# A change to a kernel

A Trainium2 kernel in Tile. Each change is traced through the code before it is run; then its result is given, and at the end why.

## The inputs

From the reference program:

~~~python
D_MODEL = 1024
BATCH = 1
SEQ = 2048
DEPTH = 1
DEC_BATCH = 8
DEC_SEQ = 16
PAST_LEN = 128
CHUNK = 64
GDN_HEADS = 4
GDN_HEAD_DIM = 128
GDN_WIDTH = GDN_HEADS * GDN_HEAD_DIM
SC_WIDTH = D_MODEL - GDN_WIDTH
GDN_CONV = 4
SC_CONV = 3
D_FF = -(-8 * D_MODEL // (3 * 256)) * 256
EPS = 1e-6
OFF_QKV = 3 * GDN_WIDTH
OFF_Z = OFF_QKV + GDN_WIDTH
OFF_B = OFF_Z + GDN_HEADS
OFF_A = OFF_B + GDN_HEADS
OFF_SB = OFF_A + SC_WIDTH
OFF_SC = OFF_SB + SC_WIDTH
IN_DIM = OFF_SC + SC_WIDTH
kernel_name = 'hybrid_gdn_shortconv_stream_step'
_drawn_inputs = setup_inputs
def setup_inputs(seed: int = 0) -> dict:
    key = jax.random.key(seed)
    ks = jax.random.split(key, 24)
    f32 = jnp.float32
    def nrm(k, shape, scale):
        return jax.random.normal(k, shape, f32) * scale
    def gain(k, shape):
        return 1.0 + 0.02 * jax.random.normal(k, shape, f32)
    dt = jnp.exp(jax.random.uniform(ks[9], (DEPTH, GDN_HEADS), f32, np.log(1e-3), np.log(1e-1)))
    return {
        'x_prompt': nrm(ks[0], (BATCH, SEQ, D_MODEL), 1.0),
        'x_sample': nrm(ks[1], (DEC_BATCH, DEC_SEQ, D_MODEL), 1.0),
        'cache_gdn_conv': nrm(ks[2], (DEPTH, DEC_BATCH, GDN_CONV - 1, 3 * GDN_WIDTH), 1.0),
        'state_gdn': nrm(ks[3], (DEPTH, DEC_BATCH, GDN_HEADS, GDN_HEAD_DIM, GDN_HEAD_DIM), 0.05),
        'cache_sc_conv': nrm(ks[4], (DEPTH, DEC_BATCH, SC_CONV - 1, SC_WIDTH), 1.0),
        'norm_mix_pre': gain(ks[5], (DEPTH, D_MODEL)),
        'w_in': nrm(ks[6], (DEPTH, D_MODEL, IN_DIM), D_MODEL ** -0.5),
        'conv_qkv_w': nrm(ks[7], (DEPTH, GDN_CONV, 3 * GDN_WIDTH), GDN_CONV ** -0.5),
        'a_log': jnp.log(jax.random.uniform(ks[8], (DEPTH, GDN_HEADS), f32, 1.0, 16.0)),
        'dt_bias': dt + jnp.log(-jnp.expm1(-dt)),
        'gdn_norm_w': gain(ks[10], (DEPTH, GDN_HEAD_DIM)),
        'conv_sc_w': nrm(ks[11], (DEPTH, SC_CONV, SC_WIDTH), SC_CONV ** -0.5),
        'w_o': nrm(ks[12], (DEPTH, D_MODEL, D_MODEL), D_MODEL ** -0.5),
        'norm_mix_post': gain(ks[13], (DEPTH, D_MODEL)),
        'norm_ffn_pre': gain(ks[14], (DEPTH, D_MODEL)),
        'w_gate': nrm(ks[15], (DEPTH, D_MODEL, D_FF), D_MODEL ** -0.5),
        'w_up': nrm(ks[16], (DEPTH, D_MODEL, D_FF), D_MODEL ** -0.5),
        'w_down': nrm(ks[17], (DEPTH, D_FF, D_MODEL), D_FF ** -0.5),
        'norm_ffn_post': gain(ks[18], (DEPTH, D_MODEL)),
    }
def setup_inputs(seed=0):
    import zlib
    import numpy as np
    out = dict(_drawn_inputs(seed))
    spreads = {}
    factors = {'gdn_norm_w': 5.744, 'norm_mix_post': 3.327, 'norm_ffn_pre': 3.429, 'norm_ffn_post': 5.037}
    for name, (base, spread) in spreads.items():
        noise = np.random.default_rng([zlib.crc32(name.encode()), seed]).standard_normal(out[name].shape)
        drawn = base * np.exp(spread * noise) if base else spread * noise
        out[name] = __import__('jax').numpy.asarray(drawn.astype(out[name].dtype))
    for name, factor in factors.items():
        out[name] = (out[name] * factor).astype(out[name].dtype)
    return out
~~~

## The kernel

This version passes the check below. Parts that the changes do not touch are left out, as marked.

~~~python
from contextlib import ExitStack
import numpy as np
import concourse.bass as bass
import concourse.tile as tile
from concourse import mybir
from concourse._compat import with_exitstack
F32 = mybir.dt.float32
F32R = mybir.dt.float32r
BF16 = mybir.dt.bfloat16
AF = mybir.ActivationFunctionType
ALU = mybir.AluOpType
PSUM = bass.MemoryType.PSUM
DRAM = bass.MemoryType.DRAM
P = 128
D = 1024
KD = D // P
# ... lines 17 to 19 left out
NT = 17
# ... lines 21 to 23 left out
EPS = 1e-6
NEG = -1.0e30
GROUPS = [[0, 1, 2, 3], [4, 5, 6, 7], [8, 9, 10], [11, 12, 16], [13, 14, 15]]
PLACE = {t: (gi, i) for gi, g in enumerate(GROUPS) for i, t in enumerate(g)}
MAXT = max(len(g) for g in GROUPS)
W1 = MAXT * P
WF = max(W1, 2 * P + NS * (LS + 3))
# ... lines 31 to 36 left out
PLAN = {0: (13, 19, 21, 25, 31, 34, 38, 51, (66, 68, 70), 75),
# ... lines 38 to 47 left out
NR, NKV, NACC = 3, 2, 3
# ... lines 49 to 59 left out
FCHUNKS = [range(0, 4), range(4, 8), range(8, 12), range(12, 16), range(16, 22)]
# ... lines 61 to 70 left out
    same = (i[:, None] // LS) == (i[None, :] // LS)
# ... lines 72 to 103 left out
):
    nc = tc.nc
    V, A, G, T = nc.vector, nc.scalar, nc.gpsimd, nc.tensor
    const = ctx.enter_context(tc.tile_pool(name="const", bufs=1))
# ... lines 108 to 126 left out
    neghalf = const.tile([P, 4 * MAXT], F32, name="neghalf")
    V.memset(neghalf, -0.5)
    def rstd(small, ss, n, scale, eps, tag):
        m = small.tile([P, n], F32, tag=tag[0] + "m", name=tag + "m")
        V.tensor_scalar(out=m, in0=ss, scalar1=scale, scalar2=eps, op0=ALU.mult, op1=ALU.add)
        r = small.tile([P, n], F32, tag=tag + "r", name=tag + "r")
        G.tensor_tensor(out=r, in0=m, in1=neghalf[:, :n], op=ALU.pow)
        return r
# ... lines 135 to 140 left out
    with ExitStack() as ph:
        psd = ps_p.enter_context(tc.tile_pool(name="psd", bufs=NPD, space=PSUM))
        pst = ps_p.enter_context(tc.tile_pool(name="pst", bufs=NPT, space=PSUM))
        gp = ph.enter_context(tc.tile_pool(name="gdn", bufs=1))
        wk = ph.enter_context(tc.tile_pool(name="wk", bufs=1))
        small = ph.enter_context(tc.tile_pool(name="small", bufs=2))
# ... lines 147 to 158 left out
        half = gp.tile([P, 4 * MAXT], F32, name="half")
# ... lines 160 to 169 left out
        cp = inner.enter_context(tc.tile_pool(name="cp", bufs=2))
# ... lines 171 to 206 left out
        def x_rows_load(tiles, i, nx):
            if not i:
                nx["ss"] = small.tile([P, 2 * MAXT], F32, tag="xss", name="xss")
                nx["hi"], nx["lo"], nx["xk"] = [], [], []
            nx["xt"] = []
            for q in range(2):
                xt = cp.tile([P, W1], F32, tag="x", name="xt")
# ... lines 214 to 216 left out
        def x_rows(i, nx):
            for q, xt in enumerate(nx["xt"]):
                acc = nx["ss"][:, q * MAXT + i:q * MAXT + i + 1]
                with tc.issue_after(mark["A"].ins):
                    A.activation(xt, xt, AF.Square, accum_out=acc)
        def x_factors(tiles, nx):
            n = len(tiles)
            ss = nx["ss"]
# ... lines 225 to 258 left out
                mark["rest"] = V.tensor_tensor(out=wl[:, c], in0=wr[:, c], in1=wh[:, c].bitcast(F32), op=ALU.subtract)
# ... lines 260 to 286 left out
        def flush(ins=None):
# ... lines 288 to 292 left out
        def conv_qkv(tiles, ci, ps, dst, rb):
# ... lines 294 to 297 left out
            acc = cp.tile([P, WF], F32, tag="acc", name="acc", bufs=NACC)
# ... lines 299 to 314 left out
            mark["V"] = taps(acc[:, :f], lambda d: R[:, d:d + f], w, 4)
            def silu():
                mark["A"] = A.activation(dst[:, :pc], acc[:, :pc], AF.Silu)
                if npr < n:
                    A.activation(sl(dst[:, pc:c]), segments(acc, pc, 0, 3 + LS)[:, :, 3:], AF.Silu)
            held_silu.append(silu)
            if rb is not None:
# ... lines 322 to 327 left out
        def sumsq(ps, n, ss, h):
            sq = cp.tile([P, W1], F32, tag="cs", name="sq")
            A.activation(sq[:, :n * P], ps[:, :n * P], AF.Square)
            V.tensor_reduce(out=ss[:, :4 * n].rearrange("p (t h) -> p h t", h=H)[:, h], in_=sq[:, :n * P].rearrange("p (t d) -> p t d", d=P),
                            axis=AX.X, op=ALU.add)
        def sm(nm, w=4 * MAXT):
            return small.tile([P, w], F32, tag=nm, name=nm)
        def finish_block(j, ps, g):
            tiles, n, rb = g["tiles"], g["n"], g["rb"]
# ... lines 337 to 339 left out
            if kind == "k":
                o = gp.tile([P, W1], F32, tag="kT", name="kT", bufs=H)
                conv_qkv(tiles, 4 + h, ps, o, rb)
                g["kT"].append(o)
# ... lines 344 to 348 left out
            if kind == "q":
                o = gp.tile([P, W1], F32, tag="qT", name="qT", bufs=H)
                conv_qkv(tiles, h, ps, o, rb)
                g["qT"].append(o)
# ... lines 353 to 356 left out
            if kind == "v":
                raw = cp.tile([P, W1], F32, tag="vraw", name="vraw", bufs=NKV)
                conv_qkv(tiles, 8 + h, ps, raw, rb)
                def later():
                    _, t3 = turned(raw, n)
                    for i in range(n):
                        A.activation(g["vt"][:, h, i], t3[:, i], AF.Copy, scale=g["rt"][:, 4 * i + h:4 * i + h + 1])
                return later
            if kind == "z":
                src = ps[:, :c]
                if rb is not None:
# ... lines 368 to 373 left out
            if kind == "C":
                g["cs"] = cs = cp.tile([P, W1], F32, tag="cs", name="cs")
                if rb is None:
# ... lines 377 to 379 left out
            if kind == "H":
                cs = g["cs"]
                g["acc"] = acc = cp.tile([P, WF], F32, tag="acc", name="acc", bufs=NACC)
                u = cp.tile([P, 3 + WF], F32, tag="R", name="u", bufs=NR)
                f = pc
                G.tensor_copy(u[:, 0:2], shist[:, h, :])
                V.tensor_mul(u[:, 2:2 + pc], cs[:, :pc], ps[:, :pc])
                G.tensor_copy(shist[:, h, :], u[:, pc:pc + 2])
# ... lines 388 to 393 left out
                mark["A"] = A.activation(acc[:, :f], u[:, 2:2 + f], AF.Copy, scale=w[:, 2:3])
                mark["V"] = taps(acc[:, :f], lambda d: u[:, d:d + f], w, 3)
            if kind == "B":
                acc = g["acc"]
                last = h == 3 and g["gi"] + 1 == len(GROUPS)
                yo = wk.tile([P, W1], F32, tag="ye", name="yo") if last else cp.tile([P, W1], F32, tag="cs", name="yo")
                V.tensor_mul(yo[:, :pc], acc[:, :pc], ps[:, :pc])
                if pc < c:
                    V.tensor_mul(v(yo), segments(acc, pc, 0, 2 + LS)[:, :, 2:], v(ps))
                if rb is not None:
                    V.tensor_mul(yo[:, :c], yo[:, :c], rb[:, :c])
                if last:
                    last_stores.append((mixs[g["gi"]][:, h, :], yo[:, :c]))
                else:
                    nc.scalar.dma_start(out=mixs[g["gi"]][:, h, :], in_=yo[:, :c])
        def gate_matmuls(hi, lo, n, ks=range(KD), ps=None):
            ps = ps or bank()
            for k in ks:
                for v in (hi, lo):
                    T.matmul(ps[:16, :n * P], wba[:, k, :], v[k][:, :n * P], start=(k == 0 and v is hi), stop=(k == KD - 1 and v is lo))
            return ps
        def gate_parts(nx, n):
# ... lines 416 to 422 left out
            A.activation(bsb[:, :c], ps[:, :c], AF.Identity, scale=gsct[:, 0:1], bias=gbia[:, 0:1])
            nx["bsb"] = bsb
        def gate_products(g, ps):
# ... lines 426 to 429 left out
            A.activation(bsb[:, :c], src, AF.Identity, scale=gsct[:16, 0:1], bias=gbia[:16, 0:1])
            g["bsb"] = bsb
        def gate_rates(g):
            n, bsb = g["n"], g["bsb"]
            ps = bank()
            w = 16 if g["rb"] is not None else P
# ... lines 436 to 445 left out
            else:
                V.tensor_reduce(out=y3, in_=ps[:, :P * n].rearrange("p (t q c) -> p t c q", q=4, c=32)[:, :, 0:8], axis=AX.X, op=ALU.add)
            V.tensor_scalar_max(mx[:, :m], yv[:, :m], 0.0)
            V.scalar_tensor_tensor(ab[:, :m], yv[:, :m], -1.0, yv[:, :m], op0=ALU.mult, op1=ALU.max)
            A.activation(e[:, :m], ab[:, :m], AF.Exp, scale=-1.0)
            V.tensor_scalar_add(u[:, :m], e[:, :m], 1.0)
            A.activation(l[:, :m], u[:, :m], AF.Ln)
            V.scalar_tensor_tensor(cr[:, :m], u[:, :m], -1.0, e[:, :m], op0=ALU.add, op1=ALU.subtract)
# ... lines 454 to 462 left out
        def gate_sums(g):
# ... lines 464 to 480 left out
            with tc.issue_after(A.activation(tl[:, :m], tl[:, :m], AF.Exp).ins):
# ... lines 482 to 487 left out
                A.activation(sb[:, :m].rearrange("p (t h) -> p t h", h=H), g["sp3"][:, :n, 0:4], AF.Exp, scale=-1.0)
# ... lines 489 to 502 left out
        def decay_mask(g, i):
            dt, nG, t = g["dt"], g["nG"], g["tiles"][i]
            with tc.issue_after(mark["V"].ins):
                for h in range(H):
                    V.scalar_tensor_tensor(dt[:, i, h, :], dt[:, i, h, :], nG[:, 4 * i + h:4 * i + h + 1],
                                           neg_s if t == SAMPLE else neg_p, op0=ALU.add, op1=ALU.add)
            if i + 1 == g["n"]:
                A.activation(dt[:, :i + 1], dt[:, :i + 1], AF.Exp)
        def decay_scale(g, i):
            dt = g["dt"][:, i]
            V.tensor_mul(dt, dt, bc(g["c2"][:, 4 * i:4 * i + 4]))
        def key_norms(g):
            m = 4 * g["n"]
            ssk, c2, rt = g["ssk"], sm("c2"), sm("rt")
            V.tensor_scalar_add(ssk[:, :m], ssk[:, :m], EPS)
            G.tensor_tensor(out=rt[:, :m], in0=ssk[:, :m], in1=half[:, :m], op=ALU.pow)
            V.reciprocal(c2[:, :m], ssk[:, :m])
            V.tensor_mul(c2[:, :m], c2[:, :m], g["beta"][:, :m])
            V.tensor_mul(g["tl"][:, :m], g["tl"][:, :m], c2[:, :m])
            g.update(c2=c2, rt=rt)
        def pair_keys(g, i):
            c = slice(i * P, (i + 1) * P)
# ... lines 525 to 528 left out
        def pair_queries(g, i):
            c = slice(i * P, (i + 1) * P)
# ... lines 531 to 534 left out
        def solve_load(g):
# ... lines 536 to 538 left out
            with tc.issue_after(wloads[-1].ins):
                nc.sync.dma_start(out=Ts, in_=half_eye)
            pk = wk.tile([P, H, P], F32, tag="kl", name="pk").rearrange("p h c -> p (h c)").rearrange("p (i x) -> p i x", i=32)
            if n < MAXT:
                G.memset(pk, 0.0)
            if g["npr"] < n:
                G.memset(U[:, g["npr"]], 0.0)
            for b in range(4):
                r = slice(32 * b, 32 * b + 32)
# ... lines 548 to 566 left out
        def level_a(g):
            n, npr, ud, td = g["n"], g["npr"], g["ud"], g["td"]
            ps = bank()
            for i in range(npr):
                for h in range(H):
                    q = (4 * i + h) * 32
                    for b in (0, 64):
                        r1, r2 = slice(b, b + 32), slice(b + 32, b + 64)
                        T.matmul(ps[r2, q:q + 32], AU[r1, i, h, r2], td[r1, i, h, :], start=True, stop=True)
# ... lines 576 to 578 left out
            with tc.issue_after(ins.ins):
                for b in range(2):
                    r = slice(32 * b, 32 * b + 32)
                    A.copy(AU[r, :npr, :, r], td[r, :npr])
                for b in range(4):
                    r = slice(32 * b, 32 * b + 32)
                    (V.tensor_copy if g["gi"] else A.copy)(U[r, :n, :, r], ud[r, :n])
            g["xs"] = xs
        def level_b(g):
            npr, ud, xs = g["npr"], g["ud"], g["xs"]
            ps = bank()
            for i in range(npr):
                for h in range(H):
                    q = (4 * i + h) * 32
                    for b in (0, 64):
                        r1, r2 = slice(b, b + 32), slice(b + 32, b + 64)
                        T.matmul(ps[r2, q:q + 32], ud[r2, i, h, :], xs[r2, i, h, 0:32], start=True, stop=True)
                        T.matmul(ps[r1, q:q + 32], xs[r2, i, h, 0:32], ud[r2, i, h, :], start=True, stop=True)
            p4 = lambda r: ps[r, 0:128 * npr].rearrange("p (t h c) -> p t h c", t=npr, h=H)
            for b in (0, 64):
                r1, r2 = slice(b, b + 32), slice(b + 32, b + 64)
                V.tensor_scalar_mul(U[r1, :npr, :, r2], p4(r1), -1.0)
                if b == 0:
                    V.tensor_scalar_mul(AU[r2, :npr, :, r1], p4(r2), -1.0)
            G.memset(AU[0:32, :npr, :, 32:64], 0.0)
        LO, HI = slice(0, 64), slice(64, 128)
# ... lines 605 to 630 left out
        def out_norm(g, i, o):
            sso = small.tile([P, H], F32, tag="sso", name="sso")
            for h in range(H):
                A.activation(junko, o[:, h, :], AF.Square, accum_out=sso[:, h:h + 1])
            e = small.tile([P, H], F32, tag="sqe", name="sqe")
            V.tensor_scalar(out=e, in0=g["ssq"][:, 4 * i:4 * i + 4], scalar1=EPS, scalar2=P * P * EPS, op0=ALU.add, op1=ALU.mult)
            V.tensor_add(e, e, sso)
            f = rstd(small, e, H, 1.0 / P, 0.0, "of")
            for h in range(H):
                A.activation(o[:, h], o[:, h], AF.Copy, scale=f[:, h:h + 1])
        def out_turn(g, i, o):
# ... lines 642 to 645 left out
            V.scalar_tensor_tensor(ot, h4(ps), g_hd, g["sz"][:, :, i * P:(i + 1) * P], op0=ALU.mult, op1=ALU.mult)
            if i + 1 < g["npr"] or g["gi"] + 1 < len(GROUPS):
                nc.scalar.dma_start(out=mixo[g["tiles"][i]], in_=ot)
            else:
                last_stores.append((mixo[g["tiles"][i]], ot))
        def tail_keys(g, i):
            kl = wk.tile([P, H, P], F32, tag="kl", name="kl")
            for h in range(H):
                A.activation(kl[:, h], g["kt"][:, h, i], AF.Copy, scale=g["tl"][:, 4 * i + h:4 * i + h + 1])
            return kl
        def chunk(g, i):
            c = slice(i * P, (i + 1) * P)
# ... lines 658 to 662 left out
            for h in range(H):
                q = 4 * i + h
                V.scalar_tensor_tensor(r[:, h], ps[:, h * P:(h + 1) * P], g["neG"][:, q:q + 1], g["vt"][:, h, i],
                                       op0=ALU.mult, op1=ALU.add)
# ... lines 667 to 670 left out
            for h in range(H):
                A.activation(o[:, h], ps[:, h * P:(h + 1) * P], AF.Copy, scale=g["eG"][:, 4 * i + h:4 * i + h + 1])
# ... lines 673 to 684 left out
            for h in range(H):
                V.scalar_tensor_tensor(Sn[:, h, :], S[:, h, :], g["eL"][:, 4 * i + h:4 * i + h + 1],
                                       ps[:, h * P:(h + 1) * P], op0=ALU.mult, op1=ALU.add)
# ... lines 688 to 697 left out
        def sample_start(g, i):
            kz, qz = (wk.tile([P, 1024], F32, tag=tg, name=nm)[:, :32 * NS] for tg, nm in (("As", "kz"), ("Ts", "qz")))
            pair = small.tile([P, 2], F32, tag="pair", name="pair", bufs=1)
            with tc.issue_after(mark["V"].ins):
                V.tensor_reduce(out=pair, in_=smask.rearrange("p (j e) -> p e j", e=2), axis=AX.X, op=ALU.add)
            G.memset(kz, 0.0)
            G.memset(qz, 0.0)
            kl = AU[:, MAXT - 1]
            G.tensor_tensor(out=kl, in0=g["kt"][:, :, i, :], in1=bc(g["tl"][:, 4 * i:4 * i + 4]), op=ALU.mult)
            smp.update(kz=kz, qz=qz, kl=kl, neG=g["neG"][:, 4 * i:4 * i + 4], r=g["vt"][:, :, MAXT - 1], yt=[q[:, W1 - P:] for q in g["qT"]],
                       o=g["sz"][:, :, W1 - P:], ye=g["dt"][:, MAXT - 1, 0:2], pair=pair)
        def sample_head(g, i, h):
            c = slice(i * P, (i + 1) * P)
# ... lines 711 to 714 left out
            for z, src in ((kz, g["kT"][h]), (qz, g["qT"][h])):
                z2, s2 = (a.rearrange("p (j x) -> p j x", j=NS // 2) for a in (z, src[:, c]))
                for e in range(2):
                    G.tensor_copy(z2[:, :, 48 * e:48 * e + LS], s2[:, :, LS * e:LS * e + LS])
# ... lines 719 to 725 left out
            V.scalar_tensor_tensor(r[:, h, :], ps[:, :P], smp["neG"][:, h:h + 1], g["vt"][:, h, i, :],
                                   op0=ALU.mult, op1=ALU.add)
# ... lines 728 to 740 left out
            for j, ps in enumerate(pss):
                r_ = slice(32 * j, 32 * j + 32)
                T.matmul(ps[:, :2 * P], kl[r_, h, :], ye[r_].rearrange("p s v -> p (s v)"), start=True, stop=True)
            for s in range(NS):
                V.scalar_tensor_tensor(st[:, s], st[:, s], g["eLs"][:, NS * h + s:NS * h + s + 1],
                                       pss[s // 2][:, s % 2 * P:s % 2 * P + P], op0=ALU.mult, op1=ALU.add)
# ... lines 747 to 756 left out
        def plan(g, nx, events):
            gi, n, npr = g["gi"], g["n"], g["npr"]
            def at(t, f, *a):
                events.setdefault(t, []).append(lambda: f(*a))
# ... lines 761 to 763 left out
            rates, sums, decay, mask, norms, pairs, load, store, levels, chunks = PLAN[gi]
# ... lines 765 to 768 left out
            for i in range(n):
                at(mask + i, decay_mask, g, i)
                at(pairs + 3 * (i // 2) + i % 2 - 1, decay_scale, g, i)
                at(pairs + 3 * (i // 2), pair_keys, g, i)
# ... lines 773 to 793 left out
            if nx is not None:
# ... lines 795 to 827 left out
        region = ph.enter_context(ExitStack())
        region.enter_context(tc.manual_schedule(engines={mybir.EngineType.PE}))
        tiles = GROUPS[0]
# ... lines 831 to 835 left out
        G.memset(idle.bitcast(F32), 0.0)
# ... lines 837 to 839 left out
        for k in range(KD):
            raw = (U if k < 4 else AU)[:, k % 4].rearrange("p h c -> p (h c)")[:, :c]
            nc.sync.dma_start(out=raw, in_=xs0[k])
            raws.append(raw)
# ... lines 844 to 847 left out
        wba_after = mark["rest"]
        for k, raw in enumerate(raws):
            if k % 2:
                sq = cp.tile([P, W1], F32, tag="cs" if k < 4 else "vraw", name="sq", bufs=2 if k < 4 else NKV)
            else:
                sq = xbuf()
                sqs.append(sq)
            with tc.issue_after(mark["cast"].ins), tc.issue_after(mark["rest"].ins):
                if k in (1, 3):
                    V.tensor_mul(sq[:, :c], raw, raw)
                else:
                    A.activation(sq[:, :c], raw, AF.Square)
# ... lines 860 to 879 left out
        G.memset(hist, 0.0)
        G.memset(shist, 0.0)
# ... lines 882 to 884 left out
        G.memset(wbag, 0.0)
        with tc.issue_after(mark["hi"].ins):
            A.copy(wba[:, :, 0:8], wba_r)
            A.activation(nega, vec[:, 141:145], AF.Exp)
        with tc.issue_after(wba_after.ins):
# ... lines 890 to 898 left out
        rx = rstd(small, psn[:, :2 * n].rearrange("p (t c) -> p t c", c=2)[:, :, 0], n, 1.0 / D, EPS, "x")
# ... lines 900 to 904 left out
        G.memset(U, 0.0)
        def constants():
            with tc.issue_after(wloads[-1].ins):
                nc.sync.dma_start(out=masks, in_=consts[:, 256:904])
        events = {9: [constants]}
        def caches():
            with tc.issue_after(wloads[-1].ins):
                nc.sync.dma_start(out=cch, in_=cache_c)
                nc.sync.dma_start(out=sch, in_=cache_s)
        for gi, tiles in enumerate(GROUPS):
            if gi == 1:
                events.setdefault(30, []).append(caches)
# ... lines 917 to 943 left out
            if nx is not None:
# ... lines 945 to 961 left out
        gpost = op.tile([P, D], F32, name="gpost")
        ojunk = op.tile([P, 512], BF16, name="ojunk")
        spare = [op.tile([P, D], F32, tag="hx", name="hx"), op.tile([P, KD, P], F32, tag="ht", name="ht"),
                 oa.tile([P, KD, P], F32, tag="mr", name="mr")]
        wo = {k: [oa.tile([P, D], F32R, name=f"{nm}{k}") for nm in ("woh", "wol")] for k in reversed(range(KD))}
# ... lines 967 to 974 left out
        for k in range(KD):
# ... lines 976 to 981 left out
            else:
                wr = op.tile([P, D], F32, tag="xo", name="wor", bufs=2)
# ... lines 984 to 986 left out
            if k < 2:
                ready_m.append(mix_split(early_m[k]))
# ... lines 989 to 991 left out
        def o_load(t):
# ... lines 993 to 999 left out
            xt = op.tile([P, D], F32, tag="xo", name="xo", bufs=2)
            nc.sync.dma_start(out=xt, in_=x[t])
            return mr, xt
        rows_in, omark = {0: o_load(0)}, {}
        def o_tile(t):
            mr, xt = rows_in.pop(t)
# ... lines 1006 to 1017 left out
            ss = op.tile([P, 4], F32, tag="oss", name="oss", bufs=2)
            for n in range(2):
                A.activation(ojunk, pss[n], AF.Square, accum_out=ss[:, n:n + 1])
            V.tensor_add(ss[:, 0:1], ss[:, 0:1], ss[:, 1:2])
            r = rstd(op, ss[:, 0:1], 1, 1.0 / D, EPS, "ox")
            for n in range(2):
                c = slice(n * 512, (n + 1) * 512)
                V.scalar_tensor_tensor(pss[n], pss[n], r, gpost[:, c], op0=ALU.mult, op1=ALU.mult)
                omark["V"] = V.tensor_add(xt[:, c], xt[:, c], pss[n])
            nc.scalar.dma_start(out=x2d[t], in_=xt)
            if t + 1 < NT:
                o_rows(t, xt, ss)
            else:
                omark["last"] = lambda: o_rows(t, xt, ss)
        def o_rows(t, xt, ss):
            for n in range(2):
                omark["A"] = A.activation(ojunk, xt[:, n * 512:(n + 1) * 512], AF.Square, accum_out=ss[:, 2 + n:3 + n])
            V.tensor_add(ss[:, 2:3], ss[:, 2:3], ss[:, 3:4])
            r = rstd(op, ss[:, 2:3], 1, 1.0 / D, EPS, "oy")
            hx = op.tile([P, D], F32, tag="hx", name="hx") if t else spare[0]
            V.tensor_scalar_mul(hx, xt, r)
# ... lines 1039 to 1057 left out
    SUMS = ("sA", "sB", "sC", "sD")
    SUMF = range(12, 20, 2)
    def down_chunk(ch):
        c = len(FCHUNKS[ch]) // 2
        def load(q):
            r = []
            for f in (FCHUNKS[ch][2 * q], FCHUNKS[ch][2 * q + 1]):
                t = dr.tile([P, D], F32, tag="dr", name="dr", bufs=4)
                with tc.issue_after(wl[0].ins) if not dring else ExitStack():
# ... lines 1067 to 1069 left out
        def part(i, q):
# ... lines 1071 to 1073 left out
            elif i == 2:
                V.tensor_sub(b12, b22, b12)
            elif i == 3:
                V.tensor_sub(b11, b22, b11)
            elif i == 5:
# ... lines 1079 to 1084 left out
            else:
                pool, b = (dr, NDR) if m < NDR else (da, NDQ) if m < NDR + 2 + NDQ else (dn, NDW - NDR - 2 - NDQ)
                w = pool.tile([P, 2, 512], F32R, tag="dw", name="dw", bufs=b)
                w = [w[:, 0], w[:, 1]]
            with tc.issue_after(cast[0].ins) if cast else ExitStack():
                A.copy(w[0], v)
            e = V if n % 3 == 2 else G
# ... lines 1092 to 1110 left out
    dorder = range(len(FCHUNKS))
    late = ctx.enter_context(ExitStack())
    KH = KD // 2
    PARTS = ("B11", "T3", "T1", "T2", "B21", "T4", "B22")
    HW = max(len(g) for g in FGROUPS) * P // 2
    with ExitStack() as ph:
        ks = ctx.enter_context(tc.tile_pool(name="ks", bufs=1, reuse_waits="tile"))
# ... lines 1118 to 1127 left out
        def ffn_sums(gi, hs, fs, sums=None, ks=range(KH)):
            hw = len(FGROUPS[gi]) * P // 2
            t3, t2 = sums or ([], [])
            for k in ks:
                b11, b12, b21, b22 = blocks(gi, hs, k)
                t3.append(fs.tile([P, HW], F32, tag="t3", name="ft3", bufs=KH)[:, :hw])
                V.tensor_sub(t3[k], b22, b12)
                V.tensor_sub(b12, b12, b11)
                t2.append(fs.tile([P, HW], F32, tag="t2", name="ft2", bufs=KH)[:, :hw])
                V.tensor_sub(t2[k], b22, b12)
            return t3, t2
        def ffn_prep(gi, hs, sums=None, fs=None):
# ... lines 1140 to 1142 left out
            for nm in PARTS:
                for k in range(KH):
                    b11, b12, b21, b22 = blocks(gi, hs, k)
                    if nm == "T3" and not sums:
                        t3.append(ks.tile([P, 512], F32R, tag=SUMS[k], name="ft3").bitcast(F32)[:, :hw])
                        V.tensor_sub(t3[k], b22, b12)
                    elif nm == "T1" and not sums:
                        V.tensor_sub(b12, b12, b11)
                    elif nm == "T2" and not sums:
                        V.tensor_sub(b12, b22, b12)
                    elif nm == "T4":
# ... lines 1154 to 1159 left out
                    X[nm][0].append(h)
                    X[nm][1].append(l)
                yield X
        with tc.tile_pool(name="fs", bufs=1, reuse_waits="tile") as fs:
# ... lines 1164 to 1168 left out
            for i in range(len(PARTS)):
                with tc.issue_after(omark["A"].ins), tc.issue_after(omark["V"].ins):
# ... lines 1171 to 1179 left out
        def gu_weights(gi, f):
            pool = fb if (gi * NF + f) % 2 else fe
            rg = pool.tile([P, D], F32, tag="rg", name="rg")
            ru = pool.tile([P, D], F32, tag="ru", name="ru")
            a11, a12, a21, a22 = rg[:, :512], rg[:, 512:], ru[:, :512], ru[:, 512:]
            e0 = V if gi else G
# ... lines 1186 to 1188 left out
            elif gi:
# ... lines 1190 to 1200 left out
            for i, (v, e) in enumerate(((a11, e0), (s[2], V), (s[0], G), (s[1], V), (a12, e0), (a22, e0), (s[3], V))):
                w = wpair()
                if v is None:
# ... lines 1204 to 1212 left out
        def ffetch(n=7):
            if n == 7 and not forder:
                return
            if not fpend or len(fpend[-1][2]) == 7:
                gi, f = forder.pop(0)
                fpend.append((gi, f, [], gu_weights(gi, f)))
            for _ in range(n):
                fpend[-1][2].append(next(fpend[-1][3]))
        def product(ps, w, b, first):
# ... lines 1222 to 1224 left out
            for k in range(KH):
                c = slice(k * P, (k + 1) * P)
                for ci, (w_, b_) in enumerate(((wh, bh), (wh, bl), (wl, bh))):
                    T.matmul(ps, w_[:, c], b_[k][:, :hw], start=(first and k == 0 and ci == 0),
                             stop=(k == KH - 1 and ci == 2), skip_group_check=not first)
# ... lines 1230 to 1243 left out
        side = ExitStack()
        ffetch(7 - NWE)
        def gate_up(gi, f, X, banks):
# ... lines 1247 to 1252 left out
            b1, b3, b4, b2 = banks
            s1, s7, s5 = ct("m1"), ct("m7"), ct("m5")
            A.copy(s1, b1)
            A.copy(s7, b3)
            ins = A.copy(s5, b4)
            with tc.issue_after(ins.ins):
                while fstores:
                    nc.scalar.dma_start(**fstores.pop(0))
            product(b1, w["A12"], X["B21"], False)
# ... lines 1262 to 1265 left out
            V.tensor_add(u2, s1, b2)
            (V if gi else G).tensor_tensor(out=s7, in0=s7, in1=s5, op=ALU.add)
            sg0 = ct("m5")
            A.activation(sg0, b1, AF.Silu)
            c21, c12 = ct("c21"), ct("c12")
            V.tensor_add(c21, u2, b3)
            (V if gi else G).tensor_tensor(out=s7, in0=s7, in1=u2, op=ALU.add)
# ... lines 1273 to 1275 left out
            q, c = kk // 2, len(FCHUNKS[ch]) // 2
# ... lines 1277 to 1286 left out
            gmark["V"] = V.tensor_mul(v2, s7, c12)
            if n % 2:
                for vi, v in enumerate((v1, v2)):
                    fstores.append(dict(out=lastd[ch][:, kk % 2, q, vi * 64:vi * 64 + 64], in_=v[:, hw - 64:hw]))
            if kk % 2:
# ... lines 1292 to 1296 left out
                for j in range(n // 2):
                    fstores.append(dict(out=partd[gi][ch][j, :, 1:7, q, :], in_=pt[:, :, j * P:(j + 1) * P]))
            else:
                fstores.append(dict(out=partd[gi][ch][:, :, 0, q, :].rearrange("j p c -> p j c"),
# ... lines 1301 to 1304 left out
        held, first_parts, gmark, fstores = {}, [], {}, []
        for gi in range(len(FGROUPS)):
            if gi:
                *_, hid = ffn_prep(gi, hs, t3)
            for f in range(NF):
                gate_up(gi, f, hid, gu_start(gi, f, hid))
                if (gi, f) == (0, 0):
                    omark["last"]()
# ... lines 1313 to 1316 left out
                if gi + 1 < len(FGROUPS):
                    if 4 <= f < 4 + KD:
                        with tc.issue_after(wl[0].ins):
                            hs.append(next(hload))
                    if f in SUMF:
                        with tc.issue_after(gmark["V"].ins):
                            t3 = ffn_sums(gi + 1, hs, fd, t3 if f > SUMF[0] else None, [SUMF.index(f)])
                elif f == 2:
                    side.close()
                    dr = late.enter_context(tc.tile_pool(name="dr", bufs=1, reuse_waits="tile", side="right"))
                    c = len(FCHUNKS[0]) // 2
                    a = dr.tile([P, 2, c * P], F32, tag="ar0", name="ar0")
                    with tc.issue_after(wl[0].ins):
                        nc.sync.dma_start(out=a, in_=partd[0][0][0, :, 0:2].rearrange("p i q c -> p i (q c)"))
                    first_parts = [dr.tile([P, 2, c * P], F32R, name=f"as0{i}") for i in range(3)]
                elif f == 4:
                    with tc.issue_after(gmark["A"].ins), tc.issue_after(gmark["V"].ins):
# ... lines 1334 to 1336 left out
                    a = dr.tile([P, 2, c * P], F32, tag="ar0", name="ar0")
                    with tc.issue_after(wl[0].ins):
# ... lines 1339 to 1341 left out
                elif f == 7:
                    with tc.issue_after(gmark["A"].ins), tc.issue_after(gmark["V"].ins):
# ... lines 1344 to 1347 left out
                elif 10 <= f < 12 + NDR:
                    with tc.issue_after(gmark["A"].ins), tc.issue_after(gmark["V"].ins):
                        prep_step(1)
    with ExitStack() as ph:
        da = ph.enter_context(tc.tile_pool(name="da", bufs=1, reuse_waits="tile"))
        dn = ph.enter_context(tc.tile_pool(name="dn", bufs=1, reuse_waits="tile"))
        MC = max(len(c) for c in FCHUNKS)
        def acc_add(dst, ps, eng=V):
            return eng.tensor_tensor(out=dst, in0=dst, in1=ps, op=ALU.add)
        def rows(u):
            gi, j = u
            g, hw = FGROUPS[gi][0] * P, len(FGROUPS[gi]) * P // 2
            n = P if j < len(FGROUPS[gi]) // 2 else 64
            return [(g + j * P, n), (g + hw + j * P, n)]
        yr = y.rearrange("t p d -> (t p) d")
        def load_x2(xt, p0, r0, n):
            while n:
                t, o = divmod(r0, P)
                m = min(n, P - o)
                nc.sync.dma_start(out=xt[p0:p0 + m], in_=x2d[t][o:o + m])
                p0, r0, n = p0 + m, r0 + m, n - m
        def split(v, e, first=False):
            n = v.shape[-1]
            a = da.tile([P, 2, MC * P // 2], F32R, tag="as", name="as", bufs=NDA)
            ins = A.copy(a[:, 0, :n], v)
            if first:
                cast[:] = [ins]
            e.tensor_tensor(out=a[:, 1, :n], in0=v, in1=a[:, 0, :n].bitcast(F32), op=ALU.subtract)
            return a
        def load_parts(src, lo, hi, front=False):
            n = src.shape[-2] * P
            a = da.tile([P, 4 * MC * P // 2], F32, tag="ar", name="ar", bufs=3)
            a = a[:, :(hi - lo) * n].rearrange("p (i c) -> p i c", c=n)
            (nc.gpsimd if front else nc.sync).dma_start(out=a, in_=src[:, lo:hi].rearrange("p i q c -> p i (q c)"))
            return [a[:, i] for i in range(hi - lo)]
        def product(ps, ch, a, i, start):
            c = len(FCHUNKS[ch]) // 2
            while (ch, i, c - 1) not in dring:
                prep_step(1)
            for q in range(c):
                w = dring[ch, i, q]
# ... lines 1389 to 1427 stand in the diff
            gi, j = u
            c = len(FCHUNKS[ch]) // 2
            end = ch == len(FCHUNKS) - 1
            src = partd[gi][ch][j]
            duo = pairs.index(u) < 2
            ready = first_parts[:2] if (ch, u) == (0, pairs[0]) else first_parts[2:] if (ch, u) == (0, pairs[1]) else []
            if duo:
                parts = ready + load_parts(src, len(ready), 7 if len(ready) == 2 else 4, not ch)
                yield
            else:
                parts = load_parts(src, 0, 2) + load_parts(src, 2, 4)
            if u == pairs[1] and not ch or u != pairs[1] and ch or not duo:
                parts += load_parts(src, 4, 7)
            if u not in acc:
                acc[u] = dn.tile([P, 4, 512], F32, name=f"acc{gi}_{j}")
            a1, a3, a2, a4 = (acc[u][:, i] for i in range(4))
            b1, b2, b3, b4 = (fbank() for _ in range(4))
            for i, (b, mid, dst) in enumerate(((b1, True, a4), (b2, True, a4), (b3, True, a4), (b4, True, a4),
                                               (b1, False, a1), (b2, False, a2), (b3, False, a3))):
                if i == 3 and len(parts) == 4:
# ... lines 1448 to 1467 stand in the diff
            a1, a2 = load_parts(src, 0, 2)
            if u not in acc:
                acc[u] = [dn.tile([P, 512], F32, name=f"accs{h}") for h in range(2)]
            c1, c2 = acc[u]
            b1, b2 = fbank(), fbank()
            a1, a2 = split(a1, V), split(a2, V)
            product(b1, ch, a1, 0, True)
            product(b2, ch, a1, 1, True)
# ... lines 1476 to 1492 stand in the diff
                gpo = dn.tile([P, D], F32, name="gpo")
                nc.sync.dma_start(out=gpo, in_=rows_[1].partition_broadcast(P))
                junk = dn.tile([P, 512], BF16, name="junkd")
            spare = 0 if end else NDW - 7 * (len(chunk) // 2) + 2
            duo = [down_pair(ch, u, False) for u in pairs[:2]]
            for i in (0, 1, 0, 0, 1, 1) + (0, 1) * 5 if not ch else (0, 1) * 8:
                next(duo[i])
            for d in duo:
                next(d, None)
            cast.clear()
# ... lines 1503 to 1514 stand in the diff
    a["x"] = np.concatenate([f["x_prompt"].reshape(16, P, D), f["x_sample"].reshape(1, P, D)])
    xt = a["x"].reshape(NT * P, D).T.reshape(KD, P, NT * P)
    a["xT"] = np.concatenate([xt[:, :, t * P:(t + 1) * P] for g in GROUPS for t in g], axis=2)
    a["xs0"] = a["xT"][:, :, :len(GROUPS[0]) * P]
    w = f["w_in"][0]
    off = {"q": 0, "k": 512, "v": 1024, "z": 1536, "B": 2056, "C": 2568, "H": 3080}
    order = [("k", h) for h in range(4)] + [("v", h) for h in range(4)] + [("q", h) for h in range(4)]
    order += [("z", h) for h in range(4)]
    for b in range(4):
        order += [("C", b), ("H", b), ("B", b)]
    a["w_in"] = np.stack([w[:, off[c] + P * b:off[c] + P * (b + 1)].reshape(KD, P, P).transpose(1, 0, 2) for c, b in order])
    w_ba = w[:, 2048:2056].reshape(KD, P, 8).transpose(1, 0, 2)
    a["w_o"] = f["w_o"][0].reshape(KD, P, D)
    gu = np.stack([f["w_gate"][0], f["w_up"][0]])
    a["w_gu"] = gu.reshape(2, KD, P, NF, P).transpose(3, 0, 2, 1, 4)
    a["w_dn"] = f["w_down"][0].reshape(NF, P, D)
    conv_w = f["conv_qkv_w"][0].reshape(4, 12, P).transpose(2, 1, 0)
    sc_w = f["conv_sc_w"][0].reshape(3, 4, P).transpose(2, 1, 0)
    gates = np.zeros((P, 6), np.float32)
    gates[:, 0:4] = f["a_log"].reshape(1, 4)
    gates[:, 4] = ([-1.0] * 4 + [1.0] * 4) * 16
    gates[4:8, 5] = f["dt_bias"].reshape(4)
    a["cache_c"] = f["cache_gdn_conv"][0].reshape(NS, 3, 12, P).transpose(3, 2, 0, 1)
    a["cache_s"] = f["cache_sc_conv"][0].reshape(NS, 2, 4, P).transpose(3, 2, 0, 1)
    a["state"] = f["state_gdn"][0]
    a["vecs"] = np.concatenate([f["norm_mix_pre"][0].reshape(KD, P).T, f["norm_ffn_pre"][0].reshape(KD, P).T,
                                f["gdn_norm_w"][0].reshape(1, P).T, conv_w.reshape(P, 48), sc_w.reshape(P, 12),
                                w_ba.reshape(P, 64), gates], axis=1)
    a["rows"] = np.concatenate([f["norm_mix_post"], f["norm_ffn_post"]])
    a["consts"] = shape_constants()
    return {k: np.ascontiguousarray(v) for k, v in a.items()}
_OUTS = [("y", (NT, P, D)), ("conv_p", (P, 12, 3)), ("sc_p", (P, 4, 2)), ("state_p", (P, H, P)),
         ("conv_s", (P, 12, NS, 3)), ("sc_s", (P, 4, NS, 2)), ("state_s", (NS, H, P, P))]
def kernel(**inputs):
# ... lines 1549 to 1552 left out
    for name, a in pack(inputs).items():
        arrays[f"in_{name}"] = a
        args.append(nc.dram_tensor(f"in_{name}", a.shape, mybir.dt.from_np(a.dtype), kind="ExternalInput").ap())
    for name, shape in _OUTS:
        args.append(nc.dram_tensor(f"out_{name}", shape, F32, kind="ExternalOutput").ap())
# ... lines 1558 to 1561 left out
    return (
        o["y"][:16].reshape(1, 2048, D),
        o["y"][16].reshape(8, 16, D),
# ... lines 1565 to 1571 left out
~~~

## The check

Each version is built for the chip and then run in the instruction-level simulator with its race detector on. The run must end, and the outputs must be finite and agree with the reference within bounds. A version can fail by a data race, a semaphore race, a deadlock, NaN or inf, wrong values, a read of memory that it has not written, or a refusal by the build. The simulator fills memory that was never written with NaN and refuses most reads of bytes that still belong to an earlier tile. Tile gives a tile its slot at its first write; tiles of one tag take their slots in the order in which the code first writes them, while other ready work may be reordered; a deadlock over slots is found when the kernel is built. The race detector takes semaphore waits and drains, with what follows from them, as order. Queue order serves between TensorE's matmuls and transposes, except in the row-tile case below; on another engine it does not order a compute instruction's write after an earlier compute instruction's read, whatever the distance. It also counts as data races, when nothing orders them, two engines on one PSUM bank and 32-partition quadrant, reads included; two matmuls from different row tiles of one tiling mode into one bank and quadrant; and two Pool instructions in which different Q7 cores both read or both write the same 16 partitions, the cores being counted from each operand's start partition. A wait on an engine's compute instruction covers its earlier compute instructions. Most reads of SBUF or PSUM bytes last written under another tensor's name are refused, padding included.

## Change 1, to the kernel above

~~~diff
--- before.py
+++ after.py
@@ -1389,39 +1389,28 @@
                 for ci, (x_, y_) in enumerate(((0, 0), (0, 1), (1, 0))):
                     T.matmul(ps, a[:, x_, q * P:(q + 1) * P], w[y_], start=(start and q == 0 and ci == 0),
                              stop=(q == c - 1 and ci == 2), skip_group_check=True)
-        def finish(v, places, tail=False, hold=False):
-            m = dr.tile([P, D], F32, tag="dr", name="xm", bufs=4).rearrange("p (h c) -> p h c", h=2) if tail else None
-            m = [m[:, h] for h in range(2)] if tail else v
+        def finish(v, places, first=0, apart=False):
+            m = dr.tile([P, D], F32, tag="dr", name="xm", bufs=4).rearrange("p (h c) -> p h c", h=2) if apart else None
+            m = [m[:, h] for h in range(2)] if apart else v
             xt = dr.tile([P, D], F32, tag="dr", name="xr", bufs=4)
             for p0, (r0, n) in places:
                 load_x2(xt, p0, r0, n)
             ss = dn.tile([P, 2], F32, tag="ss2", name="fss2", bufs=2)
-            for h in range(2):
-                A.activation(junk, v[h], AF.Square, accum_out=ss[:, h:h + 1])
-                if tail:
-                    ins = V.tensor_mul(m[h], v[h], gpo[:, 512 * h:512 * h + 512])
-            V.tensor_add(ss[:, 0:1], ss[:, 0:1], ss[:, 1:2])
-            r = rstd(dn, ss[:, 0:1], 1, 1.0 / D, EPS, "f3" if tail else "f4" if held_rows else "f2")
-            if not tail:
-                for h in range(2):
-                    ins = V.tensor_mul(v[h], v[h], gpo[:, 512 * h:512 * h + 512])
-            def rest(h, ins=None):
-                c = slice(512 * h, 512 * h + 512)
-                with tc.issue_after(ins.ins) if ins else ExitStack():
-                    ins = V.scalar_tensor_tensor(xt[:, c], m[h], r, xt[:, c], op0=ALU.mult, op1=ALU.add)
-                for p0, (r0, n) in places:
-                    (nc.scalar if (tail or hold) and not h else nc.sync).dma_start(out=yr[r0:r0 + n, c], in_=xt[p0:p0 + n, c])
-                return ins
-            if hold:
-                held_rows.append(rest)
-                return
-            if tail:
-                ins = held_rows[0](0, ins)
-            for h in range(2):
-                ins = rest(h, ins if tail else None)
-            if tail:
-                for q, h in ((0, 1), (1, 0), (1, 1)):
-                    ins = held_rows[q](h, ins)
+            r = dn.tile([P, 1], F32, tag="fr", name="fr", bufs=2)
+            def half(h):
+                A.activation(junk, v[h], AF.Square, scale=D ** -0.5, accum_out=ss[:, h:h + 1])
+                if h == first:
+                    V.tensor_scalar_add(ss[:, h:h + 1], ss[:, h:h + 1], EPS)
+                V.tensor_mul(m[h], v[h], gpo[:, 512 * h:512 * h + 512])
+            def rest():
+                V.tensor_add(ss[:, 0:1], ss[:, 0:1], ss[:, 1:2])
+                G.tensor_tensor(out=r, in0=ss[:, 0:1], in1=neghalf[:, 0:1], op=ALU.pow)
+                for h in (first, 1 - first):
+                    c = slice(512 * h, 512 * h + 512)
+                    V.scalar_tensor_tensor(xt[:, c], m[h], r, xt[:, c], op0=ALU.mult, op1=ALU.add)
+                    for p0, (r0, n) in places:
+                        (nc.scalar if apart and h == first else nc.sync).dma_start(out=yr[r0:r0 + n, c], in_=xt[p0:p0 + n, c])
+            return half, rest
         def evac(dst, ps, ch):
             return A.copy(dst, ps) if ch == 0 else acc_add(dst, ps)
         def down_pair(ch, u, last):
@@ -1448,20 +1437,27 @@
                     parts += load_parts(src, 4, 7)
                 e = V if i in ((0,) if end else (0, 3)) or (duo and not ch and len(ready) < 2) else G
                 product(b, ch, ready[i] if i < len(ready) else split(parts[i], e, duo and not ch), i, mid)
-                if dst is a4 and i:
+                if end and i > 4:
+                    V.tensor_sub(dst, dst, b)
+                elif dst is a4 and i:
                     acc_add(a4, b)
                 else:
                     evac(dst, b, ch)
+                if end and i == 3:
+                    V.tensor_sub(a2, a4, a2)
+                    V.tensor_sub(a3, a4, a3)
+                    r1, r2 = rows(u)
+                    half2, rest2 = finish((a2, a4), [(0, r2)], 1)
+                    half2(1)
+                    half1, rest1 = finish((a1, a3), [(0, r1)], 0, last)
+                if end and i > 3:
+                    (half1, half2, half1)[i - 4](i == 6)
+                    if i > 4:
+                        (rest2, rest1)[i - 5]()
                 if last:
                     prep_step(c)
                 if duo:
                     yield
-            if end:
-                V.tensor_sub(a2, a4, a2)
-                V.tensor_sub(a3, a4, a3)
-                r1, r2 = rows(u)
-                finish((a1, a3), [(0, r1)], hold=last)
-                finish((a2, a4), [(0, r2)], hold=last)
             yield
         def down_single(ch, u):
             src = lastd[ch]
@@ -1476,17 +1472,17 @@
             evac(c2, b1, ch)
             product(b1, ch, a2, 4, False)
             product(b2, ch, a2, 6, False)
-            end = ch == len(FCHUNKS) - 1
-            with tc.high_priority() if end else ExitStack():
-                ins = evac(c1, b1, ch)
-                with tc.issue_after(ins.ins) if end else ExitStack():
-                    acc_add(c2, b2)
-            if end:
+            evac(c1, b1, ch)
+            acc_add(c2, b2)
+            if ch == len(FCHUNKS) - 1:
                 r1, r2 = rows(u)
-                finish(acc[u], [(0, r1), (64, r2)], True)
+                half, rest = finish(acc[u], [(0, r1), (64, r2)])
+                half(0)
+                half(1)
+                rest()
         pairs = [(gi, j) for gi, g in enumerate(FGROUPS) for j in range(len(g) // 2)]
         single = (len(FGROUPS) - 1, len(FGROUPS[-1]) // 2)
-        acc, held_rows = {}, []
+        acc = {}
         for ch, chunk in enumerate(FCHUNKS):
             end = ch == len(FCHUNKS) - 1
             if ch == 2:
@@ -1503,12 +1499,12 @@
             if not end:
                 down_single(ch, single)
             for k, u in enumerate(pairs[2:], 2):
+                if end and k == len(pairs) - 1:
+                    down_single(ch, single)
                 for _ in down_pair(ch, u, k == len(pairs) - 1):
                     pass
                 if k <= 6:
                     prep_step(spare * (k - 1) // 5 - spare * (k - 2) // 5)
-            if end:
-                down_single(ch, single)
 def pack(i):
     f = {k: np.asarray(v) for k, v in i.items()}
     a = {}
~~~

### Trace

1. The diff, hunk by hunk.
 - `finish` no longer emits everything at once. It allocates `m` (tag "dr", only if `apart`), `xt` (tag "dr", bufs=4), `ss` (tag "ss2", bufs=2) and `r` (tag "fr", bufs=2), loads `xt`, and returns the closures `half` and `rest`.
 - `rstd` is replaced by a Square with `scale=D ** -0.5`, an EPS add on column `first`, and a Pool `pow` with `neghalf[:, 0:1]`.
 - `down_pair`: in the last chunk a2 and a3 are formed as a4-a2 and a4-a3 at i=3, and b2 and b3 are subtracted at i=5 and i=6. The row work is spread over i=3 to 6.
 - `down_single`: priority and issue edges go, and `finish` is called without `apart`.
 - `held_rows` is removed, and in the last chunk the single runs before the last pair.

2. Arithmetic of the accumulators. Do the early subtractions give the same values? Before: a2 = a4 - (a2 + b2). Now a2 = a4 - a2 at i=3, then `V.tensor_sub(dst, dst, b)` at i=5, which is a4 - a2 - b2. The same holds for a3 at i=6. a4 takes its additions at i=0 to 3 only, so it is complete when `half2(1)` squares it and multiplies it in place, and a2 and a3 have read it by then. a1 takes b1 at i=4 through `evac`, an add because ch=4, and `half1(0)` follows. Values close.

3. Indices of the halves. `(half1, half2, half1)[i - 4](i == 6)`: i=4 gives `half1(False)`, column 0, v[0]=a1. i=5 gives `half2(False)`, v[0]=a2, then `rest2`. i=6 gives `half1(True)`, v[1]=a3, then `rest1`. A bool serves as an int in `ss[:, h:h + 1]` and in `512*h`. EPS goes in once: half2 has first=1 and its call with 1 is the i=3 one; half1 has first=0 and its call is i=4. Square of x·D^-0.5 summed is the mean square, so `r` is (mean + EPS)^-0.5. The Pool operands `ss`, `neghalf` and `r` are all in SBUF. Closed.

4. Tag "dr", 4 slots. In the last chunk each pair of the duo writes two `xr` tiles at i=3, four in all. Could a weight load need a fifth while they are held? The last chunk has c=3, so 21 weights, all reused by each pair, so NDW must be at least 21. Chunk 3 (c=2) does spare = NDW - 14 + 2 steps, at least 9, plus 7·2 = 14 in its last pair, at least 23. The body of `prep_step` is left out, but the counts point to the weights being ready by then. For the last pair there are `xr`, `xr` and `xm`, three tiles. No cycle shows here.

5. Tag "ss2", 2 slots. Is each tile finished with before the third is first written? The first two pairs run as interleaved generators, `for i in ... (0, 1) * 8: next(duo[i])`, with one yield after the loads and one after each product. Call 5 on each generator runs i=3, call 6 runs i=4, call 7 runs i=5. Trace order of the `ss` writes in chunk 4:
 - d0, i=3: `half2(1)` first writes ss of (a2, a4) of pair 0: slot 0. Call it S1.
 - d1, i=3: `half2(1)` first writes that of pair 1: slot 1. Call it S2.
 - d0, i=4: `half1(0)` first writes ss of (a1, a3) of pair 0: S3, a third live tile on two slots.
 - d1, i=4: S4, a fourth.
 - d0, i=5: `half2(0)` writes column 0 of S1, and `rest2` reads S1 in the add and in the `pow`.
 S1 is released only after all its accessors, the last of which are at d0 i=5. S2's are at d1 i=5. So the write of S3 waits for work traced later than itself.

6. Is that wait harmless because other ready work may overtake it? PE's product for i=5, the subtraction from a2, and the multiply of a4 do not touch S3, and they may proceed. The instruction that S1 still needs is `A.activation(junk, v[h], AF.Square, ..., accum_out=ss[:, h:h + 1])` of `half2(0)`. It writes `junk`. `junk` is a single tile, `junk = dn.tile([P, 512], BF16, name="junkd")`, made once. The activation of `half1(0)` at i=4 writes the same bytes earlier in the trace, so the tracked write-after-write edge puts `half2(0)` behind `half1(0)`.

7. The chain for d0 is thus: `half1(0)` activation needs a slot for S3; a slot needs the release of S1 or S2; S1's release needs `half2(0)` of d0, which needs `junk` after `half1(0)` of d0. S2's release needs `half2(0)` of d1 at i=5, whose write of `junk` also comes after that same `half1(0)`. Both ways return to the blocked instruction. Does an earlier or later tile free a slot? Tag "ss2" is used only in `finish`, and `finish` is called only in the last chunk, first by these pairs. No third slot exists. The cycle closes.

8. Did the old code avoid this? It traced the whole of a `finish` call after the loop. S1 was read by its `rstd` before the next `finish` wrote its own `ss`, so at most two were live and each release depended on earlier work only. The new interleaving of half2, half1, half2 is what breaks it, doubled by the duo. With one pair alone (k ≥ 2) only two are live at once, which fits.

9. Remaining places. Tag "fr": `r` is first written in `rest`, and its readers follow in the same `rest`; two slots suffice. `down_single` now runs before the last pair: `acc[u]` and the weights of chunk 4 exist, and its 64-row halves fill xt partitions 0 to 127. `neghalf` was written at the start. The last pair's `xm` is written half by half before its reads. The lost `high_priority` and `issue_after` carried order only, with data dependencies still tracked.

10. Weighing. Values, operands and the "dr" slots show no fault. The two-slot tag "ss2" with three first writes before any release, tied back through the shared `junk`, stands on every schedule and is met while slots are assigned. The forecast is a slot deadlock found when the kernel is built.

Verdict before the run: it deadlocks (chance of passing: 7 in 100).

### Result

The version deadlocked.

~~~text
DeadlockException: Deadlock detected!
Tile xr_24122 (needed by I-24123, InstDMACopy from kernel.py::1367) is waiting for a slot of tag 'dr' of pool 'dr' (bufs=4); all of that tag's slots are held by xr_23903, xr_23910, xr_23931, xr_23938.
Tile fss2_23912 (needed by I-23955, InstActivation from kernel.py::1401) is waiting for a slot of tag 'ss2' of pool 'dn' (bufs=2); all of that tag's slots are held by fss2_23905, fss2_23933.
If the tiles on a line above must be live at the same time, raise bufs= for their tag or give some of them another tag.
  line 1554, in kernel: with tile.TileContext(nc, schedule_with_timeline_sim=TLS) as tc:
~~~

## Trying a fix

Steps 5 to 7 found this fault. The message's fss2_23905 and fss2_23933 are S1 and S2; fss2_23912, wanted by the activation I-23955, is S3. The wait of xr_24122 on 'dr' follows, since the four duo rows cannot finish. The duo needs four 'ss2' slots.

~~~diff
--- before.py
+++ after.py
@@ -1396,5 +1396,5 @@
             for p0, (r0, n) in places:
                 load_x2(xt, p0, r0, n)
-            ss = dn.tile([P, 2], F32, tag="ss2", name="fss2", bufs=2)
+            ss = dn.tile([P, 2], F32, tag="ss2", name="fss2", bufs=4)
             r = dn.tile([P, 1], F32, tag="fr", name="fr", bufs=2)
             def half(h):
~~~

The duo makes four sum tiles before the first is released, and four slots hold them, so no write waits for later work. The four 'dr' rows then drain before the third pair. Two padded slots add 64 bytes per partition, which the removed fm, f2r, f3r and f4r tiles offset together with the two of 'fr'. The left-out body of prep_step and the moved single could hide another fault, which is the smaller weight. Chance of passing: 88 in 100.

The patched version passed the check.

The pass confirms that four 'ss2' slots end the deadlock; the patched version was not run on a chip. It cures the fault and adds no order: every hunk of the change stays, the interleaved duo included, and only two more small tiles are held. The wait on 'dr' went with it. The run does not test the removed priority and issue edges, or the moved single, on their own.

## Why change 1 failed

The deciding rule comes from the check's description: tiles of one tag are first written in the order of the code, and a slot must be free at that first write. The code adds the tracked order of writes to `junk`, so a slot count below the live count cannot be saved by reordering.

Before the change, `rstd` inside each `finish` call read `ss` before the next call wrote its own, so two slots were enough.

On a chip. The build stops while the instructions are being ordered, so no program exists and nothing reaches a chip.

The trace in hindsight. The forecast was right in verdict and cause. Step 5 decided it by unrolling the generator calls (5, 6 and 7 are i=3, 4 and 5) and finding S3 as a third live tile. Steps 6 and 7 closed the cycle through `junk`, which the message does not print.

Step 5 also counted S4, and that count sets the repair: with three slots, S4 would wait on S1 through `junk` in the same way, so the tag needs four. Step 4 counted the four `xr` tiles that the message lists and found no cycle there; the 'dr' wait is a consequence. Its argument about weights rested on the left-out body of `prep_step` and an unprinted `NDW`. The trace named no second fault, and the pass shows none. The pass also settles that the bool indices of step 3 work, since the patched version keeps them.

To carry over. When a block of work is split into pieces spread over the steps of interleaved generators, list the first write and last use of each small tile in traced order across all generators, and compare the live count with `bufs`. Where the count is larger, check whether any tracked dependency, here the writes to the shared scratch tile `junk`, puts the releasing instruction behind the waiting one. With no path back of any kind, by data, by the tag's order, by another slot or by an order edge, the first write only waits.
